# A change to a kernel

A Trainium2 kernel in raw Bass. Each change is traced through the code before it is run; then its result is given, and at the end why.

## The inputs

From the reference program:

~~~python
D_MODEL = 1024
BATCH = 1
SEQ = 256
DEPTH = 2
N_MIXERS = 2
CONV_WIDTH = 3
ATTN_GROUPS = ((128, 1), (512, 4), (2048, 16))
N_GROUPS = len(ATTN_GROUPS)
HEADS_PER_GROUP = 5
HEAD_DIM = 64
ATTN_WIDTH = N_GROUPS * HEADS_PER_GROUP * HEAD_DIM
ROPE_THETA = 10000.0
D_FF = 2816
N_EXPERTS = 8
TOP_K = 2
D_FF_EXPERT = 2816
RMS_EPS = 1e-6
N_EVEN = (DEPTH + 1) // 2
N_ODD = DEPTH // 2
CTX_LEN = 256
GRID_W = 64
N_EVEN_2 = (DEPTH + 1) // 2
N_ODD_2 = DEPTH // 2
EPS = 1e-6
ML_HEADS = 4
ML_DQK = 128
ML_DV = 128
ML_CHUNK = 64
ML_QK_W = ML_HEADS * ML_DQK
ML_W = ML_HEADS * ML_DV
ML_GATES = 4 * ML_HEADS
GLA_HEADS = 4
GLA_DK = 64
GLA_DV = 128
GLA_LR = 16
GLA_TAU = 16.0
GLA_CHUNK = 32
GLA_QK_W = GLA_HEADS * GLA_DK
GLA_W = GLA_HEADS * GLA_DV
MIX_W = ML_W + GLA_W
IN_SIZES = (ML_QK_W, ML_QK_W, ML_W, ML_W, ML_GATES, GLA_QK_W, GLA_QK_W, GLA_W, GLA_W, 2 * GLA_LR)
IN_WIDTH = sum(IN_SIZES)
RW_HEAD = 64
RW_HEADS = D_MODEL // RW_HEAD
RW_DECAY_LR = 64
RW_A_LR = 64
def setup_inputs(seed=0):
    out = dict(first_inputs(seed))
    for name, value in second_inputs(seed + 1).items():
        if name != "x":
            out[name + "_2"] = value
    return out
def setup_inputs(seed=0):
    import zlib
    import numpy as np
    out = dict(_drawn_inputs(seed))
    spreads = {}
    factors = {'ffn_conv_b_2': 6.811,
     'ev_conv_b_2': 33.261,
     'ev_gla_b_2': 4.989,
     'ev_head_g_2': 64.0,
     'rw_w1_2': 8.0,
     'rw_w2_2': 8.0,
     'rw_a0_2': 4.938,
     'rw_a1_2': 5.036,
     'rw_a2_2': 4.935}
    for name, (base, spread) in spreads.items():
        noise = np.random.default_rng([zlib.crc32(name.encode()), seed]).standard_normal(out[name].shape)
        drawn = base * np.exp(spread * noise) if base else spread * noise
        out[name] = jnp.asarray(drawn.astype(out[name].dtype))
    for name, factor in factors.items():
        out[name] = (out[name] * factor).astype(out[name].dtype)
    return out
~~~

## The kernel

This version passes the check below. Parts that the changes do not touch are left out, as marked.

~~~python
import numpy as np
import concourse.bass as bass
from concourse import mybir
F32 = mybir.dt.float32
I32 = mybir.dt.int32
U32 = mybir.dt.uint32
ALU = mybir.AluOpType
ACT = mybir.ActivationFunctionType
AX = mybir.AxisListType
P = 128
D = 1024
KD = D // P
S = 256
T = 2 * S
F = 2816
KF = F // P
# ... lines 17 to 23 left out
LAT = slice(S, T)
CTX = slice(0, S)
GRID_W = 64
# ... lines 27 to 34 left out
    at, out = 0, {}
# ... lines 36 to 46 left out
WIDE = 512
class Signal:
    def __init__(self, nc, name):
        self.sem = nc.alloc_semaphore(name)
        self.base = 0
    def at(self, n):
        return self.base + n
class Share:
    def __init__(self, sem, base):
        self.sem, self.base = sem, base
    def at(self, n):
        return self.base + n
class Link:
    def __init__(self, signal, eng):
        self.s, self.eng, self.n, self.turn, self.per = signal, eng, 0, None, 0
# ... lines 62 to 79 left out
    def close(self):
        self.s.base += self.n
# ... lines 82 to 87 left out
        self.H = sb("H", [P, KD, T])
        self.W = sb("W", [P, 16384])
        self.vec = sb("vec", [P, NVEC])
        self.const = sb("const", [P, NCONST])
# ... lines 92 to 95 left out
        self.ps = nc.alloc_psum_tensor("ps", [P, 8, 512], F32)
# ... lines 97 to 102 left out
        self.hat = sb("hat", [P, 4, P])
        self.reset = sb("reset", [P, 8 * (CH + 1)])
        self.stored = [nc.alloc_semaphore(f"stored_{i}") for i in range(4)]
        self.w_in = [nc.alloc_semaphore(f"weights_in_{i}") for i in range(RING)]
        self.unit = 0
        sig = lambda n: Signal(nc, n)
        self.mm = sig("matmul_done")
# ... lines 110 to 115 left out
        self.dvel = sig("dve_order")
# ... lines 117 to 134 left out
    def v(self, name, i=0, n=1):
        s = VEC[name].start + i
        return self.vec[:, s:s + n]
    def slot(self, u):
        return (self.unit + u) % RING
    def landed(self, u):
        return 16 * ((self.unit + u) // RING + 1)
def weave(units, more, early=0):
    order, v = [(1, i) for i in range(early)], early
# ... lines 144 to 150 left out
    def __init__(self, owner, more=0, seven=0, early=0):
        self.product = {}
        self.units = -(-len(owner) // UT)
        self.order = weave(self.units, more, early)
        self.place = {x: i for i, x in enumerate(self.order)}
        self.unit_done, self.out_done, self.signals, n = [], {}, set(), 0
# ... lines 157 to 172 left out
        self.total = n
    def at(self, u):
        return self.place[0, u]
    def beside(self, u):
        i, last = self.place[0, u] + 1, len(self.order)
        while i < last and self.order[i][0] == 1:
            yield i, self.order[i][1]
            i += 1
# ... lines 181 to 183 left out
def refill(k, sp, unit_done, n_units, turn=None, per=0, total_units=None, ahead=None, first=0):
# ... lines 185 to 194 left out
def gemm(k, pe, n_out, kt, rhs, out, before, signals, first=0, turn=None, rounds=0, plan=None, ada=None, ready=None,
         abreast=1, shared_bank=False, more=None):
    at_first = [o * kt + kk for kk in range(kt) for o in range(abreast)]
    for i in [first + t for t in at_first] + list(range(first + abreast * kt, first + n_out * kt)):
        o, kk = divmod(i - first, kt)
        u, p = divmod(i, UT)
        at = u if plan is None else plan.at(u)
# ... lines 202 to 210 left out
        mm = pe.matmul(out(o), lhsT=k.ring[:, k.slot(at), p * P:(p + 1) * P], rhs=rhs(kk),
                       start=kk == 0 and not (shared_bank and o % 2), stop=kk == kt - 1, skip_group_check=shared_bank)
# ... lines 213 to 218 left out
    def __init__(self, k, groups, c, width, bank, done=None):
        self.k, self.groups, self.c, self.width, self.bank = k, groups, c, width, bank
        self.done = done or k.mm
        self.units = groups * KD // 4
        self.at = 7 if width == 1 else 22
        part = self.at + 32
        first = 0 if width == 1 else 312
# ... lines 226 to 240 left out
class Several:
    def __init__(self, *each):
        self.each = each
        self.units = sum(m.units for m in each)
        self.done = each[0].done if each else None
    def unit(self, pe, place, v):
        for m in self.each:
            if v < m.units:
                return m.unit(pe, place, v)
            v -= m.units
class Filling:
    def __init__(self, k, ada, place):
        self.k, self.ada, self.place, self.given = k, ada, place, 0
        self.done, self.base = ada.done, ada.done.base
        self.done.base += ada.units
# ... lines 256 to 259 left out
    def refill(self, sp, first=0, n=None):
# ... lines 261 to 265 left out
    def wait(self, eng, n=None):
# ... lines 267 to 274 left out
            def unit(u):
                sp.dma_start(k.ring[:, u, :], k.a["weights"][u]).then_inc(k.w_in[u], 16)
            sp.dma_start(k.vec[:, :], k.a["vectors"]).then_inc(vec_in.sem, 16)
            unit(0)
            sp.dma_start(k.X[:, :, LAT], k.a["tokens"][:, :, LAT]).then_inc(k.dma.sem, 16)
# ... lines 280 to 288 left out
        def _(pe):
            pe.wait_ge(k.dvel.sem, 3)
            for v in range(ada.units):
                ada.unit(pe, v, v)
# ... lines 293 to 308 left out
        def _(pool):
            rms.add(pool)
# ... lines 311 to 315 left out
    def __init__(self, k, ada, rows, tail):
        self.k, self.ada, self.rows, self.tail = k, ada, rows, tail
        self.copied, self.turned, self.taken = (k.shared("modulation_" + n, 1) for n in ("copied", "turned", "taken"))
        self.n = ada.width * ada.groups
    def scalar(self, act):
        act.activation(self.rows, self.k.ps[:, self.ada.bank, :], ACT.Copy).then_inc(self.copied.sem, 1)
# ... lines 322 to 332 left out
        link = Link(k.dvel, dve)
# ... lines 334 to 340 left out
        def _(act):
            finish.scalar(act)
        @block.tensor
        def _(pe):
            finish.tensor(pe)
        @block.vector
        def _(dve):
            finish.vector(dve)
def finish1(k, ada, i, rows, late=None):
    def tail(dve, link, columns):
        def add(m, first, n, at):
            link(dve.tensor_tensor(m.rearrange("p (o s h) -> p o s h", s=4, h=1), columns[:, first:first + n],
                                   k.v("mod_b", at, 4 * n).rearrange("p (o s h) -> p o s h", s=4, h=1), ALU.add))
# ... lines 354 to 372 left out
def ada1(k, bank, groups=6, done=None):
    return Modulation(k, groups, 0, 1, bank, done)
def ada2(k, bank, done=None):
# ... lines 376 to 378 left out
    def __init__(self, k, name, blocks, at, squares=KD):
# ... lines 380 to 385 left out
        self.first = True
# ... lines 387 to 409 left out
    def __init__(self, k):
        self.k = k
        self.tiles = [k.W[:, 12288 + S * i:12288 + S * (i + 1)] for i in range(KD)]
        self.squares, self.added, self.sums = (k.shared(f"context_{n}", c) for n, c in (("squares", KD), ("added", KD - 1), ("sums", 1)))
        self.kept = k.sm[:, 420:422]
    def scalar(self, act):
        for i in range(KD):
            act.activation(self.tiles[i], self.k.X[:, i, CTX], ACT.Square).then_inc(self.squares.sem, 1)
# ... lines 418 to 429 left out
    def vector(self, dve):
        dve.wait_ge(self.sums.sem, self.sums.at(1))
        dve.tensor_copy(self.kept, self.k.ps[:, 3, 0:2])
class Beside(Rms):
    def __init__(self, k, cols, sq, total):
        super().__init__(k, "beside", range(cols.start // P, cols.stop // P), 400)
        self.added = k.shared("beside_added", KD - 2)
        n = cols.stop - cols.start
        self.sq, self.total = [x[:, 0:n] for x in sq], total[:, 0:n]
    def square(self, act, o, src):
        if o >= 2:
            act.wait_ge(self.added.sem, self.added.at(max(1, o - 2)))
        act.activation(self.sq[o % 2], src, ACT.Square).then_inc(self.squares.sem, 1)
# ... lines 443 to 459 left out
        self.cols, self.n = cols, n
# ... lines 461 to 465 left out
        at = 2 if o == 0 else o % 2
# ... lines 467 to 502 left out
    def __init__(self, k, cols, scale, shift, rms):
        self.k, self.cols, self.scale, self.shift, self.rms = k, cols, scale, shift, rms
        self.halves = [(h, c) for h, c in enumerate((CTX, LAT)) if c.start >= cols.start and c.stop <= cols.stop]
        self.normed, self.h = k.shared("normed", KD), k.shared("input_ready", KD)
    def tensor(self, pe):
        self.rms.add_tiles(pe)
        self.rms.to_all(pe)
    def vector(self, dve):
        k, cols = self.k, self.cols
        self.rms.invert(dve)
        for i in range(KD):
            dve.tensor_tensor(k.H[:, i, cols], k.X[:, i, cols], k.ps[:, Rms.SPREAD, cols], ALU.mult).then_inc(self.normed.sem, 1)
# ... lines 515 to 522 left out
    def ready(self, eng, i):
        eng.wait_ge(self.h.sem, self.h.at(i + 1))
# ... lines 525 to 528 left out
        self.rms.SPREAD = 7
        self.before, self.Y, self.n = before, Y, cols.stop - cols.start
        self.part, self.changed, self.odd = k.shared("part", KD), k.shared("changed", KD - 3), k.shared("odd_changed", 3)
        self.sums_of_x, self.tail = k.sm[:, 408:412], k.sm[:, 412:416]
    def tensor(self, pe):
        self.before.add_last(pe)
        self.before.to_all(pe)
        self.rms.to_all(pe)
    def vector(self, dve, then=lambda i: None, later=0):
        k, cols, Y, before, rms = self.k, self.cols, self.Y, self.before, self.rms
        own = rms.own
        link = Link(k.dvel, dve)
# ... lines 541 to 548 left out
        both = k.ps[:, Ahead.SUMS, 0:2 * NB].rearrange("p (s b) -> p s b", s=2)
# ... lines 550 to 584 left out
    def pool(self, pool):
        k, cols = self.k, self.cols
        for i in self.BY_POOL:
            pool.wait_ge(self.part.sem, self.part.at(self.PARTS.index(i) + 1))
            pool.tensor_tensor(k.X[:, i, cols], k.X[:, i, cols], self.Y[:, i, 0:self.n], ALU.add).then_inc(self.odd.sem, 1)
# ... lines 590 to 604 left out
        self.before = k.sm[:, 400:404]
        self.six, self.context, self.part = k.sm[:, 402:408], k.sm[:, 420:422], k.sm[:, 416:418]
        self.sums_of_x = k.sm[:, 408:412]
    def tensor(self, pe):
        k, rms = self.k, self.rms
# ... lines 610 to 619 left out
        k, rms, part = self.k, self.rms, self.part
        columns = k.ps[:, Rms.COLUMNS, :]
        link = Link(k.dvel, dve)
        dve.tensor_scalar(rms.r[:, 0:2], self.context, 1.0 / D, EPS, ALU.mult, ALU.add)
        total = self.pairs[0]
# ... lines 625 to 652 left out
        k, rms = self.k, self.rms
# ... lines 654 to 670 left out
    def __init__(self, k, layer, which, cols):
        self.k, self.layer, self.which, self.cols = k, layer, which, cols
        self.g = k.sm[:, 0:16].rearrange("p (t h) -> p t h", h=2)
        self.known = k.shared("gate_known", 1)
        self.halves = [(h, c) for h, c in enumerate((CTX, LAT)) if c.start >= cols.start and c.stop <= cols.stop]
    def vector(self, dve):
        v = 3 * self.which + 2
        dve.tensor_tensor(self.g, self.k.mod2[:, self.layer, v * 8:v * 8 + 8, :],
                          self.k.v("norm_g2", self.layer * 32 + (2 * self.which + 1) * 8, 8).unsqueeze(2).to_broadcast([P, 8, 2]),
                          ALU.mult).then_inc(self.known.sem, 1)
# ... lines 681 to 696 left out
        def _(pe):
            rms.add_tiles(pe)
            rms.to_all(pe)
        @block.scalar
        def _(act):
            rms.take_root(act)
# ... lines 703 to 714 left out
    n_out, h, units = 24, S // 2, 12
# ... lines 716 to 718 left out
    unit_done, out_done, signals, total = p.unit_done, p.out_done, p.signals, p.total
    done = {("C21", 0): 8, ("C12", 0): 8, ("first", 0): 2}
    for n, name in enumerate(("S1", "S3", "S2", "S4")):
        done[name, 1] = n + 1
    for n, name in enumerate(("T1", "T3", "T2", "T4")):
        done[name, 0] = n + 5
# ... lines 725 to 731 left out
    seven = Seven(k, p, k.H[:, :, LAT], S, (n_out + 8) * S, done)
    seven.top = lambda u: Z[:, CONV_ORDER[2 * u], h:S]
    seven.bottom = lambda u: Z[:, CONV_ORDER[2 * u + 1], :]
# ... lines 735 to 738 left out
            sp.dma_start(k.X[:, :, CTX], k.a["tokens"][:, :, CTX]).then_inc(k.dma.sem, 16)
# ... lines 740 to 748 left out
                pe.wait_ge(k.act.sem, k.act.at(done["first", u - 1]))
            def sums_done(u):
                pe.wait_ge(k.dve.sem, k.dve.at(done["S4", u] if u > 1 else done["T4", 0]))
# ... lines 752 to 776 left out
                dve.wait_ge(k.act.sem, k.act.at(done["first", u]))
                dve.wait_ge(k.dve.sem, k.dve.at(done["C12", u]))
# ... lines 779 to 786 left out
            def gated(u):
                outputs(u)
                for i in (2 * u - 16, 2 * u - 15):
                    link.mark(dve.tensor_tensor(tmp[:, i, :], tmp[:, i, :], Z[:, i, :], ALU.mult))
# ... lines 791 to 807 left out
def stage_out_residual(k, x, gate, rms, finishes, context=None):
    nc = k.nc
    unit_done, out_done, signals, total = plan([i // KD for i in range(8 * KD)])
    with nc.Block() as block:
        @block.sync
        def _(sp):
            refill(k, sp, unit_done, U_SQ)
# ... lines 815 to 840 left out
        def _(pool):
            if context:
                context.pool(pool)
            rms.add(pool)
# ... lines 845 to 848 left out
    P1, P6, P7, P5, P2, P4, P3 = range(1, 8)
    FIRST, SEVENTH, FIFTH, SIXTH = 0, 1, 2, 3
    def __init__(self, k, plan, B, n, at, done):
        self.k, self.plan, self.h, self.done = k, plan, n // 2, done
        h = self.h
        self.B = lambda a, b: B[:, 4 * a - 4:4 * a, h * b - h:h * b]
# ... lines 855 to 858 left out
        self.T = [None] + [take(4 * h).rearrange("p (k t) -> p k t", k=4) for _ in range(4)]
        self.S = [take(4 * WIDE).rearrange("p (s n) -> p s n", s=4) for _ in range(2)]
# ... lines 861 to 864 left out
    def quarter(self, u):
        w = self.k.ring[:, self.k.slot(self.plan.at(u)), :]
        return lambda a, b: w[:, WIDE * (2 * a + b - 3):WIDE * (2 * a + b - 2)]
    def bank(self, b):
        return self.k.ps[:, b, 0:self.h]
    def product_done(self, eng, u, n):
        eng.wait_ge(self.k.mm.sem, self.k.mm.at(self.plan.product[u] + n))
# ... lines 872 to 896 left out
    def copy_first(self, act, u):
        self.product_done(act, u, self.P1)
        act.activation(self.x1[u % 2], self.bank(self.FIRST), ACT.Copy).then_inc(self.k.act.sem, 1)
# ... lines 900 to 967 left out
        def _(sp):
            refill(k, sp, unit_done, len(p.order))
# ... lines 970 to 982 left out
            def before_down(o):
                pe.wait_ge(k.dve.sem, k.dve.at(dves if o < 4 else dves + o - 3))
                if o == 7:
                    finish.tensor(pe)
# ... lines 987 to 1013 left out
        def _(pool):
            rms.add(pool)
# ... lines 1016 to 1069 left out
        def _(sp):
            sp.dma_start(pos, k.a["positions"]).then_inc(k.dma.sem, 16)
            refill(k, sp, unit_done, 12)
# ... lines 1073 to 1127 left out
        def _(sp):
            sp.dma_start(mask, k.a["attn_mask"]).then_inc(k.dma.sem, 16)
            fill.refill(sp, 0, 12)
            sp.wait_ge(k.dma.sem, k.dma.at(16))
# ... lines 1132 to 1140 left out
        def _(act):
            act.activation(sin, sin, ACT.Sin).then_inc(k.act.sem, 1)
            act.activation(cos, cos, ACT.Sin).then_inc(k.act.sem, 1)
# ... lines 1144 to 1166 left out
        def _(sp):
            fill.refill(sp, 12, 12)
# ... lines 1169 to 1207 left out
        def _(sp):
            fill.refill(sp, 24)
# ... lines 1210 to 1321 left out
        def _(sp):
            sp.dma_start(k.W[:, 8192:8192 + 4 * S], k.a["scan_mask"]).then_inc(k.dma.sem, 16)
# ... lines 1324 to 1349 left out
        def _(pool):
            pool.iota(moe.columns.bitcast(I32), pattern=[[1, 2 * P]], base=0,
                      channel_multiplier=0).then_inc(k.pool.sem, 1)
# ... lines 1353 to 1542 left out
def stage_experts(k, moe, gate):
# ... lines 1544 to 1556 left out
    with nc.Block() as block:
# ... lines 1558 to 1569 left out
        def _(pe):
# ... lines 1571 to 1611 left out
            for g in range(groups):
                for c in range(CHUNKS):
                    for half in range(2):
                        w = {}
                        for r in ((0, 1, 2), (2, 0, 1))[half]:
# ... lines 1617 to 1623 left out
                            for kk in range(4):
# ... lines 1625 to 1627 left out
                                for e, first, n, at in ROUNDS[r]:
                                    mm = pe.matmul(ps[at:at + n, r, :], lhsT=moe.Hg[:, kt, FIRST * e + first:FIRST * e + first + n],
                                                   rhs=w[e][:, kk * WIDE:(kk + 1) * WIDE], start=kt == 0, stop=kt == KD - 1,
                                                   skip_group_check=True)
# ... lines 1632 to 1641 left out
                for u in range(KF // 2):
                    w = [weights(g, KF + u, e) for e in range(4)]
                    wait(pe, "a", nth(g, u, 2) + 1)
                    for r in ((0, 1, 2), (2, 0, 1))[u % 2]:
                        for f in (2 * u, 2 * u + 1):
                            for half in range(2):
# ... lines 1648 to 1650 left out
                                for e, first, n, to in ROUNDS[r]:
                                    mm = pe.matmul(ps[to:to + n, 3 - 3 * half + r, :], lhsT=moe.A[:, f, r, to:to + n],
                                                   rhs=w[e][:, at:at + 512], start=f == 0, stop=f == KF - 1,
                                                   skip_group_check=True)
# ... lines 1655 to 1688 left out
        def _(dve):
# ... lines 1690 to 1697 left out
            def gated(g):
# ... lines 1699 to 1712 left out
            def take(g, o):
                wait(dve, "given", KD * g + o + 1)
                x = k.X[:, o, LAT]
                dve.scalar_tensor_tensor(x, ps[:, 3 + o % 2, 0:S], gate(o), x, ALU.mult, ALU.add).then_inc(sem["x"].sem, 1)
# ... lines 1717 to 1743 left out
class SecondSlots:
    def __init__(self, k, moe, gate, unit0):
        self.k, self.moe, self.gate, self.unit0 = k, moe, gate, unit0
        self.uses = [len(range(s, EXPERT_UNITS, 4)) for s in range(4)]
        self.side = k.W[:, 8192:16384].rearrange("p (s n) -> p s n", s=4)
    def landed(self, eng, u, t):
        eng.wait_ge(self.k.side_in[u % 4], t * (16 * self.uses[u % 4]) + 16 * (u // 4 + 1))
    def slot(self, t):
        k = self.k
        return Slot(k, self.moe, t, k.mm2, k.act2, k.dve2, lambda u: self.side[:, u % 4, :], lambda eng, u: self.landed(eng, u, t))
    def turns(self, eng, body, last=lambda: None):
        n = eng.value_load(self.moe.n_over[0:1, 0:1], min_val=0, max_val=5)
        with eng.If(n > 0):
            with eng.Fori(0, n) as t:
                body(t)
                eng.wait_ge(self.k.dve2.sem, self.slot(t).value(self.k.dve2, DVE_SLOT))
                last()
    def sync(self, sp):
        k = self.k
        def body(t):
            first = sp.value_load(self.moe.over_unit[0:1, bass.ds(t, 1)], min_val=0, max_val=GROUP_UNITS + 3)
            for u in range(EXPERT_UNITS):
                if u >= 4:
                    sp.wait_ge(k.mm2.sem, self.slot(t).value(k.mm2, MM_UNIT[u - 4]))
# ... lines 1768 to 1770 left out
    def tensor(self, pe):
        self.turns(pe, lambda t: self.slot(t).tensor(pe))
    def scalar(self, act):
        self.turns(act, lambda t: self.slot(t).scalar(act))
    def vector(self, dve):
        self.turns(dve, lambda t: self.slot(t).vector(
            dve, dve.value_load(self.moe.over[0:1, bass.ds(t, 1)], min_val=0, max_val=2 * NE - 1), self.gate))
class Square:
    def __init__(self, k, cols, Y, gate, rms):
        self.k, self.cols, self.Y, self.gate, self.rms = k, cols, Y, gate, rms
        self.n = cols.stop - cols.start
        self.unit_done, self.out_done, self.signals, self.total = plan([i // KD for i in range(8 * KD)])
    def vector(self, dve):
        k = self.k
        link = Link(k.dvel, dve)
        for o in range(KD - 1):
            dve.wait_ge(k.act.sem, k.act.at(o + 1))
            self.rms.cross(dve, link, o, self.Y)
        link.close()
    def scalar(self, act, out, done=lambda o: o):
        k = self.k
        for o in range(8):
            act.wait_ge(k.mm.sem, k.mm.at(self.out_done[done(o)]))
            self.rms.square(act, o, out(o))
            self.gate.out(act, self.Y, o, out(o)).then_inc(k.act.sem, 1)
    def end(self):
        k = self.k
# ... lines 1798 to 1815 stand in the diff
        dve.wait_ge(k.act.sem, k.act.at(f + 1))
        dve.tensor_tensor(A[:, f, :], k.ps[:, (2 * f + 1) % 4, 0:n], conv[:, f % 2, 0:n],
                          ALU.mult).then_inc(k.dve.sem, 1)
    with nc.Block() as block:
        @block.sync
        def _(sp):
            refill(k, sp, unit_done, len(p.order))
        @block.tensor
        def _(pe):
            pre.tensor(pe)
            def before(o):
                if o >= 4:
# ... lines 1828 to 1845 stand in the diff
            gate.vector(dve)
# ... lines 1847 to 1871 stand in the diff
                        ins.then_inc(k.dve.sem, 1)
# ... lines 1873 to 1884 stand in the diff
            rms.add(pool)
        @block.scalar
        def _(act):
            pre.scalar(act)
            for f in range(KF):
                act.wait_ge(k.dve.sem, k.dve.at(conv_done(f)))
                act.activation(conv[:, f % 2, 0:n], conv[:, f % 2, 0:n], ACT.Gelu_apprx_tanh).then_inc(k.act.sem, 1)
            for o in range(8):
                act.wait_ge(k.mm.sem, k.mm.at(out_done[down0 + o]))
                if o == 0:
# ... lines 1895 to 1906 stand in the diff
def up_done(f):
    return 2 * f + 3 if f < KF - 1 else 2 * KF
class Even:
    def __init__(self, k):
        W = k.W
# ... lines 1912 to 1914 left out
        self.gate = t(6144, 8)
# ... lines 1916 to 1918 left out
        self.C = [[W[:, 14864:15376], W[:, 15376:15888]], [k.hat[:, :, :].rearrange("p a b -> p (a b)"), k.reset[:, 0:T]]]
# ... lines 1920 to 1924 left out
        self.rows, self.w2, self.I, self.F, self.e, self.B = (self.gate[:, i, :] for i in range(6))
        self.L = [[free(0), free(1)], [free(2), free(3)]]
def stage_even_project(k, ev, pre, slots):
    nc = k.nc
    n_out = 21
    owner = [i // KD for i in range(n_out * KD)]
    unit_done, out_done, signals, total = plan(owner)
# ... lines 1932 to 1936 left out
    conv = range(1, 9)
# ... lines 1938 to 1941 left out
    with nc.Block() as block:
# ... lines 1943 to 1949 left out
        def _(pe):
# ... lines 1951 to 1957 left out
            def before(o):
                if o == 4:
                    pe.wait_ge(sem["rows"], 1)
                elif 5 <= o < 13:
                    pe.wait_ge(sem["conv"], o - 4)
# ... lines 1963 to 1982 left out
            for u in range(m_units):
                pe.wait_ge(k.w_in[k.slot(U_EV + u)], k.landed(U_EV + u))
# ... lines 1985 to 1998 left out
        def _(dve):
            order = [0]
# ... lines 2001 to 2143 left out
def stage_even_mix(k, ev, done, square):
# ... lines 2145 to 2172 left out
    with nc.Block() as block:
# ... lines 2174 to 2348 left out
        def _(act):
            def decay(n):
                j, l, z = steps[n]
                C, E, D = ev.C[j][z], mx.E[n % 2], mx.D[n % 2]
# ... lines 2353 to 2469 left out
        def _(pool):
# ... lines 2471 to 2481 left out
            def scale(i):
# ... lines 2483 to 2493 left out
        def _(dve):
# ... lines 2495 to 2499 left out
            def initial(j):
                dve.wait_ge(sem["gram"], j + 1)
                for h in range(2):
                    bank = (5 + h) if j == 0 else (7, 3)[h]
# ... lines 2504 to 2521 left out
            def place(n):
# ... lines 2523 to 2546 left out
            def normalise(u):
                h, z = divmod(u, 2)
                dve.wait_ge(sem["av"], u + 1)
                both = ps[:, 2:4, 0:258].rearrange("p a (t c) -> p a t c", t=2)
# ... lines 2551 to 2575 left out
            def gated(i):
                dve.wait_ge(sem["turned"], i + 1)
                o = order[i]
                dve.scalar_tensor_tensor(ev.gate[:, o, :], ps[:, i % 2, :], k.v("headg", o), ev.gate[:, o, :],
                                         ALU.mult, ALU.mult).then_inc(sem["gated"], 1)
# ... lines 2581 to 2614 left out
    square.end()
# ... lines 2616 to 2620 left out
def block2_even(k, slots):
    both = slice(0, T)
# ... lines 2623 to 2625 left out
    Y = k.W[:, 11264:15360].rearrange("p (o t) -> p o t", o=KD)
    free = halves_of(k.W[:, 15360:16384])
    tiles = lambda x: ([x(i) for i in range(3)], [x(i) for i in range(3, 6)])
    beside_square = tiles(lambda i: k.W[:, (3 + i) * T:(4 + i) * T])
    rms = Ahead(k, both, halves_of(k.W[:, 0:2 * T]), k.W[:, 2 * T:3 * T], *beside_square)
    stage_even_mix(k, ev, done, Square(k, both, Y, Gate(k, 0, 0, both), rms))
    ada = ada2(k, 6)
# ... lines 2633 to 2639 stand in the diff
def first_low(k):
    return k.W[:, LOW:LOW + 512]
def stage_rwkv_project(k, pre):
    nc = k.nc
    XX = k.W[:, 0:4096].rearrange("p (o t) -> p o t", o=KD)
    XB = [k.W[:, 4096 * (b + 1):4096 * (b + 2)].rearrange("p (o t) -> p o t", o=KD) for b in range(2)]
    out = k.W[:, 12288:14336].rearrange("p (o t) -> p o t", o=4)
    owner = [i // KD for i in range(27 * KD)]
    unit_done, out_done, signals, total = plan(owner)
    last = [7, 15, 23, 24, 25, 26]
    tokens = lambda n: LAT if n in (0, 5) else slice(0, T)
    rows = S // GRID_W
    place = lambda o: k.ps[:, o // 2, (o % 2) * S:(o % 2) * S + S]
    turned, shifted = k.shared("turned", KD), k.shared("shifted", 2 * KD)
    with nc.Block() as block:
        @block.sync
        def _(sp):
            refill(k, sp, unit_done, 14, ahead=14)
            sp.wait_ge(k.mm.sem, k.mm.at(out_done[last[1]]))
            sp.dma_start(first_low(k), k.a["rw_tiles"][0]).then_inc(k.low_in[0], 16)
        @block.tensor
        def _(pe):
            pre.tensor(pe)
            for n in range(6):
# ... lines 2664 to 2668 left out
                if n == 0:
                    gemm(k, pe, KD, KD, lambda kk: XB[0][:, kk, LAT], place, before, signals, abreast=KD, shared_bank=True,
                         ready=lambda eng, kk: eng.wait_ge(k.dve.sem, k.dve.at(kk + 1)))
# ... lines 2672 to 2675 left out
        def _(dve):
            def shift(i):
                quarter = i // 2
# ... lines 2679 to 2683 left out
                xg, hg = (y[:, LAT].rearrange("p (r c) -> p r c", r=rows) for y in (x, h))
# ... lines 2685 to 2699 left out
            for n in range(1, 6):
                if n >= 2:
                    dve.wait_ge(k.mm.sem, k.mm.at(out_done[last[n - 2]]))
# ... lines 2703 to 2705 left out
        def _(pool):
            pre.pool(pool)
        @block.scalar
        def _(act):
            def then(i):
                pre.ready(act, i)
                act.activation(XX[:, i, :], k.H[:, i, :], ACT.Copy, scale=-1.0).then_inc(turned.sem, 1)
            pre.scalar(act, then)
            for o in range(24):
                act.wait_ge(k.mm.sem, k.mm.at(out_done[o | 1 if o < KD else o]))
# ... lines 2716 to 2718 left out
                act.activation(out[:, o % 4, c], place(o) if o < KD else k.ps[:, o % 4, c], ACT.Copy).then_inc(k.act.sem, 1)
                act.wait_ge(k.act.sem, k.act.at(o + 1))
                act.dma_start(k.a["rkv"][o % 8, :, o // 8, c], out[:, o % 4, c]).then_inc(k.stored[o % 4], 16)
            for o, f in ((24, ACT.Tanh), (25, ACT.Copy)):
                act.wait_ge(k.mm.sem, k.mm.at(out_done[o]))
                act.activation(k.X[:, 2 * (o - 24):2 * (o - 24) + 2, CTX],
                               k.ps[:, o % 4, :].rearrange("p (a t) -> p a t", a=2), f).then_inc(k.act.sem, 1)
            act.wait_ge(k.mm.sem, k.mm.at(out_done[26]))
            act.activation(k.X[:, 5, CTX], k.ps[:, 2, LAT], ACT.Sigmoid).then_inc(k.act.sem, 1)
# ... lines 2728 to 2733 left out
class Scan:
    TILES = 8
    SA, U, Y = (3, 4), (5, 6), 7
    def __init__(self, k):
# ... lines 2738 to 2794 left out
def stage_rwkv(k, square):
# ... lines 2796 to 2798 left out
    E = float(np.exp(-0.5))
# ... lines 2800 to 2808 left out
    LOW_BANK = ((2, 0, 1), (2, 2, 2))
    GRAM, TOK = ((2, 0), (1, 2)), ((1, 2, 0), (0, 1, 2))
# ... lines 2811 to 2820 left out
    with nc.Block() as block:
# ... lines 2822 to 3258 left out
        def _(dve):
# ... lines 3260 to 3268 left out
            order = [0]
# ... lines 3270 to 3339 left out
            for j in range(TILES):
                s, q, n = j - 1, j - 2, j + 1
                ahead, behind = inside(n), inside(q)
# ... lines 3343 to 3396 left out
            square.gate.vector(dve)
# ... lines 3398 to 3405 left out
            square.vector(dve)
    square.end()
def block2_rwkv(k, pre):
    stage_rwkv_project(k, pre)
    Y = k.W[:, 11264:15360].rearrange("p (o t) -> p o t", o=KD)
    free = halves_of(k.W[:, 15360:16384])
    tiles = lambda x: ([x(i) for i in range(3)], [x(i) for i in range(3, 6)])
    beside_square = tiles(lambda i: k.W[:, (3 + i) * T:(4 + i) * T])
    rms = Ahead(k, LAT, halves_of(k.W[:, 0:2 * T]), k.W[:, 2 * T:3 * T], *beside_square)
# ... lines 3415 to 3421 stand in the diff
    first, second, third, fourth = ada1(k, 6, 4), ada1(k, 6, 8), ada1(k, 6), ada1(k, 7, done=k.between)
    fifth = ada2(k, 6, done=k.between)
    beside = lambda at: Beside(k, LAT, halves_of(k.W[:, at:at + 2 * T]), k.W[:, at + 2 * T:at + 3 * T])
    rms = beside(10240)
    stage_start(k, first, rms)
    finish_alone(k, finish1(k, first, 0, k.W[:, 0:WIDE]))
    x = stage_conv_in(k, second, norm1(k, 0, rms))
    finish = finish1(k, second, 1, k.W[:, 0:WIDE], late=0)
    rms = beside(10240)
    stage_out_residual(k, x, gate(0), rms, [finish])
    pre, rms = norm1(k, 1, rms), beside(6144)
    stage_swiglu(k, 1, third, pre, rms, finish1(k, third, 2, k.W[:, 15360:15360 + WIDE]))
    stage_attention(k, norm1(k, 2, rms), Several(fourth, fifth))
    rms = beside(10240)
    finishes = [finish1(k, fourth, 3, k.W[:, 0:WIDE]), finish2(k, fifth, 0, k.W[:, WIDE:2 * WIDE])]
    context = ContextSums(k)
    stage_out_residual(k, k.H[:, :, LAT], gate(2), rms, finishes, context)
# ... lines 3439 to 3465 left out
def woven(own, *more, early=0):
    more = np.concatenate(more)
# ... lines 3468 to 3486 left out
def layout(i):
# ... lines 3488 to 3494 left out
    for g in range(NE // 4):
        e = slice(4 * g, 4 * g + 4)
        up = np.stack([i["moe_w_gate"][0, e], i["moe_w_up"][0, e]], axis=2)
        up = up.reshape(4, 2, 4, P, 2, F // S, S).transpose(5, 1, 0, 3, 2, 4, 6)
# ... lines 3499 to 3519 left out
    rows, bias = np.zeros((D, P), np.float32), np.zeros((P, 1), np.float32)
# ... lines 3521 to 3526 left out
    up = lambda l: np.split(i["ffn_w_up_2"][l], 2, axis=1)
# ... lines 3528 to 3577 left out
def kernel(**inputs):
# ... lines 3579 to 3583 left out
    aps = {n: nc.dram_tensor(n, a.shape, mybir.dt.from_np(a.dtype), kind="ExternalInput").ap() for n, a in arrays.items()}
    aps["out"] = nc.dram_tensor("out", (P, KD, S), F32, kind="ExternalOutput").ap()
# ... lines 3586 to 3589 left out
~~~

## The check

Each version is built for the chip and then run in the instruction-level simulator with its race detector on. The run must end, and the outputs must be finite and agree with the reference within bounds. A version can fail by a data race, a semaphore race, a deadlock, NaN or inf, wrong values, a read of memory that it has not written, or a refusal by the build. The simulator fills memory that was never written with NaN and refuses most reads of bytes that still belong to an earlier tile.

## Change 1, to the kernel above

~~~diff
--- before.py
+++ after.py
@@ -1798,18 +1798,15 @@
         k.mm.base += self.total
         k.act.base += 8
         k.unit += U_SQ
-def stage_conv_ffn(k, layer, cols, Y, ada, pre, rms, finish=None, ahead=True):
+def stage_last_ffn(k, Y, pre, rms):
     nc = k.nc
-    n = cols.stop - cols.start
-    both = n == T
+    layer, cols, n = 1, LAT, S
     A = k.W[:, 0:KF * n].rearrange("p (o t) -> p o t", o=KF)
     conv = k.W[:, 15360:15360 + 2 * T].rearrange("p (b t) -> p b t", b=2)
     owner = [t // KD for t in range(2 * KF * KD)] + [2 * KF + t // KF for t in range(KD * KF)]
-    p = Plan(owner, ada.units, early=min(KD, ada.units))
+    p = Plan(owner)
     unit_done, out_done, signals, total = p.unit_done, p.out_done, p.signals, p.total
     down0 = 2 * KF
-    lat0 = n - S
-    rows = S // GRID_W
     gate = Gate(k, layer, 1, cols)
     def up(dve, f):
         dve.wait_ge(k.mm.sem, k.mm.at(out_done[2 * f + 1]))
@@ -1828,18 +1825,13 @@
                     f = o // 2 - 2
                     pe.wait_ge(k.dve.sem, k.dve.at(conv_done(f) if o % 2 == 0 else up_done(f)))
             gemm(k, pe, down0, KD, lambda kk: k.H[:, kk, cols], lambda o: k.ps[:, o % 4, 0:n], before, signals,
-                 plan=p, ada=ada, ready=pre.ready, abreast=2,
-                 more=(lambda kk: ada.unit(pe, p.place[1, kk], kk)) if ada.units else None)
+                 ready=pre.ready, abreast=2)
             def before_down(o):
                 pe.wait_ge(k.dve.sem, k.dve.at(down0))
                 if o >= 4:
                     pe.wait_ge(k.act.sem, k.act.at(KF + o - 3))
-                if o == 7 and finish:
-                    finish.tensor(pe)
             gemm(k, pe, 8, KF, lambda kk: A[:, kk, :], lambda o: k.ps[:, o % 4, 0:n], before_down,
-                 signals, first=down0 * KD, plan=p, ada=ada)
-            if ahead:
-                rms.add_totals(pe)
+                 signals, first=down0 * KD)
         @block.vector
         def _(dve):
             pre.vector(dve)
@@ -1847,25 +1839,14 @@
             link = Link(k.dvel, dve)
             for f in range(KF):
                 y, x = conv[:, f % 2, 0:n], k.ps[:, (2 * f) % 4, 0:n]
-                w = lambda a, b: k.v("fcw", layer * 9 * KF + (3 * a + b) * KF + f)
+                w = lambda j: k.v("fcw", layer * 9 * KF + j * KF + f)
                 dve.wait_ge(k.mm.sem, k.mm.at(out_done[2 * f]))
                 if f >= 2:
                     dve.wait_ge(k.dve.sem, k.dve.at(up_done(f - 2)))
-                link(dve.tensor_scalar(y, x, w(1, 1), k.v("fcb", layer * KF + f), ALU.mult, ALU.add))
-                taps = []
-                if both:
-                    taps += [(y[:, 1:S], x[:, 0:S - 1], w(1, 0)), (y[:, 0:S - 1], x[:, 1:S], w(1, 2))]
-                yg = y[:, lat0:n].rearrange("p (r c) -> p r c", r=rows)
-                xg = x[:, lat0:n].rearrange("p (r c) -> p r c", r=rows)
-                for dr in (-1, 0, 1):
-                    for dc in (-1, 0, 1):
-                        if dr == 0 and dc == 0:
-                            continue
-                        r0, r1 = max(0, -dr), rows - max(0, dr)
-                        c0, c1 = max(0, -dc), GRID_W - max(0, dc)
-                        taps.append((yg[:, r0:r1, c0:c1], xg[:, r0 + dr:r1 + dr, c0 + dc:c1 + dc], w(dr + 1, dc + 1)))
-                for j, (yo, xo, ww) in enumerate(taps):
-                    ins = dve.scalar_tensor_tensor(yo, xo, ww, yo, ALU.mult, ALU.add)
+                link(dve.tensor_scalar(y, x, w(4), k.v("fcb", layer * KF + f), ALU.mult, ALU.add))
+                taps = [*latent_taps(y, x)]
+                for j, (yo, xo, at) in enumerate(taps):
+                    ins = dve.scalar_tensor_tensor(yo, xo, w(at), yo, ALU.mult, ALU.add)
                     if j < len(taps) - 1:
                         link(ins)
                     else:
@@ -1873,12 +1854,7 @@
                 if f > 0:
                     up(dve, f - 1)
             up(dve, KF - 1)
-            for o in range(KD - 1 if ahead else 0):
-                dve.wait_ge(k.act.sem, k.act.at(KF + o + 1))
-                rms.cross(dve, link, o, Y)
             link.close()
-            if finish:
-                finish.vector(dve)
         @block.gpsimd
         def _(pool):
             pre.pool(pool)
@@ -1895,12 +1871,278 @@
                     act.wait_ge(k.dve.sem, k.dve.at(2 * KF))
                 rms.square(act, o, k.ps[:, o % 4, 0:n])
                 gate.out(act, Y, o, k.ps[:, o % 4, 0:n]).then_inc(k.act.sem, 1)
-                if o == 5 and finish:
+    k.mm.base += total
+    k.act.base += KF + 8
+    k.dve.base += 2 * KF
+    k.unit += len(p.order)
+class Halved(Seven):
+    SIXTH = 4
+    BANKS = ((3, 0, 1), (2, 5, 7))
+    def __init__(self, k, plan, done):
+        self.k, self.plan, self.h, self.done = k, plan, S, done
+        h = S
+        self.B = lambda a, b: k.H[:, 4 * a - 4:4 * a, h * b - h:h * b]
+        tokens = lambda at: k.W[:, at:at + 4 * h].rearrange("p (k t) -> p k t", k=4)
+        self.T = [None, tokens(11264), tokens(12288), self.B(1, 2), tokens(13312)]
+        levels = k.const[:, 3 * P:17 * P]
+        self.S2, self.S3, self.S4 = (levels[:, i * WIDE:(i + 1) * WIDE] for i in range(3))
+        self.x1 = levels[:, 3 * WIDE:3 * WIDE + h]
+        hat = k.hat[:, :, :].rearrange("p a b -> p (a b)")
+        self.u2, self.u3 = hat[:, 0:h], hat[:, h:2 * h]
+        self.c12 = k.reset[:, 0:h]
+        self.up = [k.W[:, 14336 + i * T:14336 + (i + 1) * T] for i in range(2)]
+    def first(self, u):
+        return self.bank(self.BANKS[u % 2][0])
+    def seventh(self, u):
+        return self.bank(self.BANKS[u % 2][1])
+    def fifth(self, u):
+        return self.bank(self.BANKS[u % 2][2])
+    def made(self, eng, name, u):
+        eng.wait_ge(self.k.dve.sem, self.k.dve.at(self.done[name, u]))
+    def products(self, pe, u):
+        k, T, B = self.k, self.T, self.B
+        A = self.quarter(u)
+        place = self.plan.at(u)
+        def product(a, b, out, start, stop):
+            for kk in range(4):
+                mm = pe.matmul(out, lhsT=a[:, kk * P:(kk + 1) * P], rhs=b[:, kk, :], start=start and kk == 0,
+                               stop=stop and kk == 3, skip_group_check=True)
+            mm.then_inc(k.mm.sem, 1)
+        pe.wait_ge(k.w_in[k.slot(place)], k.landed(place))
+        if u >= 3:
+            self.made(pe, "context", u - 2)
+        product(A(1, 1), B(1, 1), self.first(u), True, False)
+        self.made(pe, *(("S2", u) if u > 1 else ("T2", 0)))
+        product(self.S2, T[2], self.bank(self.SIXTH), True, True)
+        if u == 1:
+            self.made(pe, "T3", 0)
+        elif u == 2:
+            self.made(pe, "latents", 0)
+        else:
+            self.made(pe, "C21", u - 2)
+        product(self.S3, T[3], self.seventh(u), True, False)
+        if u == 2:
+            self.made(pe, "A", 0)
+        elif u >= 3:
+            self.made(pe, "C12", u - 2)
+        product(A(2, 1), T[1], self.fifth(u), True, False)
+        pe.wait_ge(k.act.sem, k.act.at(self.done["x1", u]))
+        product(A(1, 2), B(2, 1), self.first(u), False, True)
+        self.made(pe, "U3", u)
+        product(A(2, 2), T[4], self.seventh(u), False, True)
+        self.made(pe, "C22", u)
+        self.made(pe, "S4", u)
+        product(self.S4, B(2, 2), self.fifth(u), False, True)
+    def tokens(self, dve):
+        k, T, B = self.k, self.T, self.B
+        dve.tensor_tensor(T[1], B(1, 2), B(1, 1), ALU.subtract).then_inc(k.dve.sem, 1)
+        self.made(dve, "T1", 0)
+        dve.tensor_tensor(T[2], B(2, 2), T[1], ALU.subtract).then_inc(k.dve.sem, 1)
+        self.made(dve, "T2", 0)
+        dve.tensor_tensor(T[4], B(2, 1), T[2], ALU.subtract).then_inc(k.dve.sem, 1)
+    def over_first(self, dve):
+        dve.tensor_tensor(self.T[3], self.B(2, 2), self.B(1, 2), ALU.subtract).then_inc(self.k.dve.sem, 1)
+    def first_sums(self, dve, u):
+        k, A = self.k, self.quarter(u)
+        place = self.plan.at(u)
+        dve.wait_ge(k.w_in[k.slot(place)], k.landed(place))
+        dve.tensor_tensor(self.S3, A(1, 1), A(2, 1), ALU.subtract).then_inc(k.dve.sem, 1)
+        dve.tensor_tensor(A(2, 1), A(2, 1), A(2, 2), ALU.add).then_inc(k.dve.sem, 1)
+    def second_sum(self, dve, u):
+        A = self.quarter(u)
+        self.made(dve, "S1", u)
+        dve.tensor_tensor(self.S2, A(2, 1), A(1, 1), ALU.subtract).then_inc(self.k.dve.sem, 1)
+    def fourth_sum(self, dve, u):
+        self.made(dve, "S2", u)
+        dve.tensor_tensor(self.S4, self.quarter(u)(1, 2), self.S2, ALU.subtract).then_inc(self.k.dve.sem, 1)
+    def copy_first(self, act, u):
+        self.product_done(act, u, self.P1)
+        if u > 1:
+            self.made(act, "U2", u - 1)
+        act.activation(self.x1, self.first(u), ACT.Copy).then_inc(self.k.act.sem, 1)
+    def second_and_third(self, dve, u):
+        k = self.k
+        self.product_done(dve, u, self.P6)
+        dve.wait_ge(k.act.sem, k.act.at(self.done["x1", u]))
+        dve.tensor_tensor(self.u2, self.bank(self.SIXTH), self.x1, ALU.add).then_inc(k.dve.sem, 1)
+        self.product_done(dve, u, self.P7)
+        self.made(dve, "U2", u)
+        dve.tensor_tensor(self.u3, self.seventh(u), self.u2, ALU.add).then_inc(k.dve.sem, 1)
+    def up_latents(self, dve, u):
+        self.product_done(dve, u, self.P5)
+        self.made(dve, "U3", u)
+        dve.tensor_tensor(self.up[u % 2][:, LAT], self.fifth(u), self.u3, ALU.add).then_inc(self.k.dve.sem, 1)
+    def up_context(self, dve, u):
+        self.product_done(dve, u, self.P4)
+        dve.tensor_tensor(self.up[u % 2][:, CTX], self.seventh(u), self.u2, ALU.add).then_inc(self.k.dve.sem, 1)
+    def latents(self, dve, u):
+        self.product_done(dve, u, self.P3)
+        dve.tensor_tensor(self.c12, self.fifth(u), self.u2, ALU.add).then_inc(self.k.dve.sem, 1)
+def latent_taps(y, x):
+    rows = S // GRID_W
+    yg, xg = (t.rearrange("p (r c) -> p r c", r=rows) for t in (y, x))
+    for dr in (-1, 0, 1):
+        for dc in (-1, 0, 1):
+            if dr == 0 and dc == 0:
+                continue
+            r0, r1 = max(0, -dr), rows - max(0, dr)
+            c0, c1 = max(0, -dc), GRID_W - max(0, dc)
+            yield yg[:, r0:r1, c0:c1], xg[:, r0 + dr:r1 + dr, c0 + dc:c1 + dc], 3 * (dr + 1) + dc + 1
+def context_taps(y, x):
+    return (y[:, 1:S], x[:, 0:S - 1], 3), (y[:, 0:S - 1], x[:, 1:S], 5)
+def stage_both_ffn(k, Y, ada, pre, rms, finish):
+    nc = k.nc
+    layer, cols = 0, slice(0, T)
+    A = k.W[:, 0:KF * T].rearrange("p (o t) -> p o t", o=KF)
+    conv = k.W[:, 15360:15360 + 2 * T].rearrange("p (b t) -> p b t", b=2)
+    owner = [t // KD for t in range(2 * KF * KD)] + [2 * KF + t // KF for t in range(KD * KF)]
+    p = Plan(owner, ada.units, seven=KF, early=KD)
+    unit_done, out_done, signals, total = p.unit_done, p.out_done, p.signals, p.total
+    down0 = 2 * KF
+    gate = Gate(k, layer, 1, cols)
+    tap = lambda f, j: k.v("fcw", layer * 9 * KF + j * KF + f)
+    center, bias = (lambda f: tap(f, 4)), (lambda f: k.v("fcb", layer * KF + f))
+    by_dve = [("S3", 1), ("S1", 1), ("S2", 1), ("S4", 1), ("T1", 0), ("T2", 0), ("T4", 0), ("T3", 0)]
+    by_act = [("center", 0)]
+    for u in range(1, KF):
+        if u > 1:
+            by_dve += [("C12", u - 1), ("S4", u)]
+            by_act += [("center", u - 1)]
+        by_dve += [("latents", u - 1), ("U2", u), ("U3", u)]
+        if u + 1 < KF:
+            by_dve += [("S3", u + 1), ("S1", u + 1)]
+        by_dve += [("C22", u)] + [("S2", u + 1)] * (u + 1 < KF) + [("context", u), ("A", u - 1), ("C21", u)]
+        by_act += [("x1", u), ("gelu", u - 1), ("context_center", u)]
+    by_dve += [("C12", KF - 1), ("latents", KF - 1), ("A", KF - 1)]
+    by_act += [("center", KF - 1), ("gelu", KF - 1)]
+    done = {x: n + 1 for by in (by_dve, by_act) for n, x in enumerate(by)}
+    dves, acts = len(by_dve), len(by_act)
+    seven = Halved(k, p, done)
+    with nc.Block() as block:
+        @block.sync
+        def _(sp):
+            refill(k, sp, unit_done, len(p.order))
+        @block.tensor
+        def _(pe):
+            pre.tensor(pe)
+            gemm(k, pe, 2, KD, lambda kk: k.H[:, kk, cols], lambda o: k.ps[:, o, :], lambda o: None, signals,
+                 plan=p, ada=ada, ready=pre.ready, abreast=2, more=lambda kk: ada.unit(pe, p.place[1, kk], kk))
+            for u in range(1, KF):
+                seven.products(pe, u)
+                for place, v in p.beside(u):
+                    ada.unit(pe, place, v)
+            def before_down(o):
+                if o == 0:
+                    seven.made(pe, "C21", KF - 2)
+                elif o < 4:
+                    seven.made(pe, "A", KF - 1)
+                else:
+                    pe.wait_ge(k.act.sem, k.act.at(acts + o - 3))
+                if o == 7:
+                    finish.tensor(pe)
+            gemm(k, pe, 8, KF, lambda kk: A[:, kk, :], lambda o: k.ps[:, o % 4, :], before_down, signals,
+                 first=down0 * KD, plan=p, ada=ada, ready=lambda eng, kk: seven.made(eng, "A", kk))
+            rms.add_totals(pe)
+        @block.vector
+        def _(dve):
+            link = Link(k.dvel, dve)
+            def taps(name, f, each):
+                for j, (yo, xo, w) in enumerate(each):
+                    ins = dve.scalar_tensor_tensor(yo, xo, tap(f, w), yo, ALU.mult, ALU.add)
+                    if j < len(each) - 1:
+                        link(ins)
+                    else:
+                        ins.then_inc(k.dve.sem, 1)
+            def first_taps():
+                dve.wait_ge(k.act.sem, k.act.at(done["center", 0]))
+                y, x = conv[:, 0, :], k.ps[:, 0, :]
+                taps("latents", 0, [*context_taps(y, x), *latent_taps(y[:, LAT], x[:, LAT])])
+            def of_context(f):
+                dve.wait_ge(k.act.sem, k.act.at(done["context_center", f]))
+                taps("context", f, context_taps(conv[:, f % 2, :], seven.first(f)))
+            def of_latents(f):
+                dve.wait_ge(k.act.sem, k.act.at(done["center", f]))
+                taps("latents", f, [*latent_taps(conv[:, f % 2, LAT], seven.c12)])
+            def gated(f):
+                dve.wait_ge(k.act.sem, k.act.at(done["gelu", f]))
+                if f:
+                    seven.made(dve, "C21", f)
+                up = seven.up[f % 2] if f else k.ps[:, 1, :]
+                dve.tensor_tensor(A[:, f, :], up, conv[:, f % 2, :], ALU.mult).then_inc(k.dve.sem, 1)
+            pre.vector(dve)
+            gate.vector(dve)
+            seven.first_sums(dve, 1)
+            seven.second_sum(dve, 1)
+            seven.fourth_sum(dve, 1)
+            pre.ready(dve, KD - 1)
+            seven.tokens(dve)
+            dve.wait_ge(k.mm.sem, k.mm.at(out_done[1]))
+            seven.over_first(dve)
+            for u in range(1, KF):
+                if u > 1:
+                    seven.latents(dve, u - 1)
+                    seven.fourth_sum(dve, u)
+                    of_latents(u - 1)
+                else:
+                    first_taps()
+                seven.second_and_third(dve, u)
+                if u + 1 < KF:
+                    seven.first_sums(dve, u + 1)
+                seven.up_latents(dve, u)
+                if u + 1 < KF:
+                    seven.second_sum(dve, u + 1)
+                of_context(u)
+                gated(u - 1)
+                seven.up_context(dve, u)
+            seven.latents(dve, KF - 1)
+            of_latents(KF - 1)
+            gated(KF - 1)
+            for o in range(KD - 1):
+                dve.wait_ge(k.act.sem, k.act.at(acts + o + 1))
+                rms.cross(dve, link, o, Y)
+            link.close()
+            finish.vector(dve)
+        @block.gpsimd
+        def _(pool):
+            pre.pool(pool)
+            rms.add(pool)
+        @block.scalar
+        def _(act):
+            def centered(f, out, src):
+                act.activation(out, src, ACT.Identity, scale=center(f), bias=bias(f)).then_inc(k.act.sem, 1)
+            def gelu(f):
+                seven.made(act, "latents", f)
+                y = conv[:, f % 2, :]
+                act.activation(y, y, ACT.Gelu_apprx_tanh).then_inc(k.act.sem, 1)
+            def latents_centered(f):
+                seven.made(act, "C12", f)
+                centered(f, conv[:, f % 2, LAT], seven.c12)
+            pre.scalar(act)
+            act.wait_ge(k.mm.sem, k.mm.at(out_done[0]))
+            centered(0, conv[:, 0, :], k.ps[:, 0, :])
+            for u in range(1, KF):
+                if u > 1:
+                    latents_centered(u - 1)
+                seven.copy_first(act, u)
+                gelu(u - 1)
+                seven.product_done(act, u, seven.P2)
+                if u > 1:
+                    seven.made(act, "A", u - 2)
+                centered(u, conv[:, u % 2, CTX], seven.first(u))
+            latents_centered(KF - 1)
+            gelu(KF - 1)
+            for o in range(8):
+                act.wait_ge(k.mm.sem, k.mm.at(out_done[down0 + o]))
+                if o == 0:
+                    act.wait_ge(k.dve.sem, k.dve.at(dves))
+                rms.square(act, o, k.ps[:, o % 4, :])
+                gate.out(act, Y, o, k.ps[:, o % 4, :]).then_inc(k.act.sem, 1)
+                if o == 5:
                     act.wait_ge(k.mm.sem, k.mm.at(unit_done[p.place[1, ada.units - 1]]))
                     finish.scalar(act)
     k.mm.base += total
-    k.act.base += KF + 8
-    k.dve.base += 2 * KF
+    k.act.base += acts + 8
+    k.dve.base += dves
     k.unit += len(p.order)
 def conv_done(f):
     return 1 if f == 0 else 2 * f
@@ -2633,7 +2875,7 @@
     pre = AfterY(k, both, *parts2(k, 0, 1), rms, Y)
     beside_ffn = tiles(lambda i: k.H[:, 1 + i, :])
     rms = Ahead(k, both, free, k.hat[:, :, :].rearrange("p a b -> p (a b)"), *beside_ffn)
-    stage_conv_ffn(k, 0, both, Y, ada, pre, rms, finish2(k, ada, 1, k.H[:, 0, :]))
+    stage_both_ffn(k, Y, ada, pre, rms, finish2(k, ada, 1, k.H[:, 0, :]))
     return AfterY(k, both, *parts2(k, 1, 0), rms, Y)
 RW_ORDER = (0, 2, 3, 1, 4, 5)
 LOW = 14336
@@ -3415,7 +3657,7 @@
     stage_rwkv(k, Square(k, LAT, Y, Gate(k, 1, 0, LAT), rms))
     pre = AfterY(k, LAT, *parts2(k, 1, 1), rms, Y)
     rms = Beside(k, LAT, free, k.hat[:, :, :].rearrange("p a b -> p (a b)"))
-    stage_conv_ffn(k, 1, LAT, Y, Several(), pre, rms, ahead=False)
+    stage_last_ffn(k, Y, pre, rms)
     stage_last(k, Y, rms)
 def block1(k):
     gate = lambda i: (lambda o: k.mod1[:, i, 16 + o:17 + o])
~~~

### Trace

1. Hunks in order.
 - `stage_conv_ffn` becomes `stage_last_ffn`: layer 1, LAT, n=256, with no ada, no finish and no cross. Its taps move to `latent_taps`.
 - New `Halved`: seven products per weight unit. Banks are (3,0,1) for even u, (2,5,7) for odd u, and 4 for the sixth. Scratch lies in `k.const[3P:17P]`, `k.hat`, `k.reset`, W 11264:15360 and H[0:4, LAT].
 - New `stage_both_ffn`, whose counts come from `by_dve` and `by_act`.
 - The two callers change.

2. Last stage. `Plan(owner)` has no ada, so place equals unit and `gemm` may omit the plan. The removed blocks hung on `both`, `finish`, `ahead` or `ada`, none of them active in the old call. Tap index 3*(dr+1)+dc+1 equals the old 3a+b, and the centre is 4. `conv_done` and `up_done` remain. This hunk changes no values.

3. Does the algebra hold? S1=A21+A22 (in place), S2=S1-A11, S3=A11-A21, S4=A12-S2. T1=B12-B11, T2=B22-T1, T3=B22-B12, and T4=B21-T2 (negated). Products are issued P1, P6, P7, P5, P2, P4, P3, matching `range(1, 8)`. First holds P1+P2=C11. u2=P1+P6, u3=u2+P7, and C22=P5+u3. Seventh then adds A22*(B21-T2), so seventh+u2=C21. Fifth adds S4*B22, so fifth+u2=C12. `quarter` gives columns 0, 512, 1024, 1536: four k-tiles each of outputs 2u and 2u+1. Correct.

4. Do the counts match issue order?
 - DVE start: S3,S1,S2,S4,T1,T2,T4,T3 = 1..8.
 - u=1: latents0=9, U2=10, U3=11, S3(2)=12, S1(2)=13, C22(1)=14, S2(2)=15, context1=16, A0=17, C21(1)=18.
 - u=2: C12(1)=19, S4(2)=20, latents1=21, and so on. The code calls them in that order.
 - u=21 skips the next sums in both list and code; the tail is C12, latents, A.
 - ACT: center0, x1(1), gelu0, context_center1, center1, x1(2), and so on to center21, gelu21. It matches.

5. PSUM reuse.
 - First: P1(3) rewrites bank 2 after `"context", u - 2`. Context(1) waits context_center(1), which follows the x1 copy, so all readers are done.
 - Sixth: S2(u) comes after U2(u-1).
 - Seventh: u=2 takes bank 0 after latents(0), which follows center(0); from u=3 it waits C21(u-2).
 - Fifth: u=2 takes bank 1 after A(0); from u=3 it waits C12(u-2).
 - Within a unit, P2 waits x1, P4 waits U3, and P3 waits C22. No bank is written while DVE or ACT reads it.
 The Trainium skill's PSUM page says `first_mm` clears the whole bank's bits in the quadrants written. Each bank holds one open group here, so no neighbour is lost.

6. Bank 7 also carries the pre-normalisation `SPREAD`. P5(1) to bank 7 follows T3, which DVE issues after `pre.vector`, `pre.ready(dve, KD - 1)` and the first gemm's completion. Banks 4 and 5 are first written after T2, likewise behind `pre.vector`.

7. SBUF overwrites within the loop.
 - S3(u+1) follows U3(u), which waited P7(u). S2(u+1) follows C22(u), after P6(u). S4(u) follows C12(u-1), after P3(u-1).
 - x1(u) waits U2(u-1).
 - `u2`: center(u-1) waits C12(u-1), and DVE waits center(u-1) before U2(u).
 - `up[u % 2]`: A(u-2) is in iteration u-1, and before C22(u) DVE waits U3(u), a later count.
 - `conv[u % 2]`: the context half waits A(u-2); the latent half waits C12(u), later still.
 - `c12`: its readers, center(u-1) and the latent taps, are done before C12(u).

8. Same-engine read-after-write. The vector page warns that DRAIN does not make a dependent read safe. S2 waits S1, S4 waits S2, T2 waits T1, T4 waits T2, U3 waits U2, and C22 waits U3. Taps use `link` between neighbours, and each final tap increments `k.dve`, which gelu waits. Gelu(u-1) waits latents(u-1), which comes after context(u-1), so both halves are complete.

9. T3 overwrites H[0:4, LAT]. T1, the other reader of B12, is covered by the T1 wait in `tokens`; the first gemm, which reads all of H, is covered by `out_done[1]`. The products use B11, B21, B22 and T only. Nothing reads the old B12 later.

10. T1, T2, T4 and `up` cover Y at W 11264:15360, which `pre` still reads, partly on Pool. DVE writes them after H is ready for every i; H is made from X with Y added, and Pool's adds publish `odd`. The connecting waits are in left-out lines. Y is rewritten at the end by ACT after `dves` and the down product, so T and `up` are finished.

11. Can it deadlock? In iteration u DVE needs P3(u-1); PE issued it after C22(u-1) and S4(u-1), both earlier. P6(u) needs S2(u), made in iteration u-1. x1(u) follows center(u-1), which needs C12(u-1), the iteration's first item. `first_sums(u + 1)` needs the next weights before C22(u), so the ring must hold the two units and any ada unit between them. RING is left out, but between two neighbouring weight units the weave has only a few ada units left after the early eight. The ring slot itself is safe: P3, last of a unit, waits S4, DVE's last use of that slot.

12. The down pass. o=0 takes bank 0, last seventh(20)=KF-2, hence the C21 wait; its operands wait A(kk). o=1..3 wait A(21), after all readers of banks 1 to 3. o=4 waits acts+1. ACT's o=0 waits `dves`, so the squares over conv, the total in `hat` and the tiles in H follow the last DVE read. ACT reaches `finish.scalar` at o=5, before PE's o=7.

13. `link` is now created before `pre.vector`, which uses its own Link on `k.dvel`. Does the base go stale? `Link` stores the signal, `close` adds to `self.s.base`, and `Signal.at` reads the base when called. It does not.

14. Engine operands: Identity takes [P,1] scale and bias, which the scalar page allows. Pool gains no new instruction. `levels` is 14*128=1792=3*512+256 columns, an exact fit. Whether const blocks 3..16 are needed later is decided in left-out lines. `hat` and `reset` are already scratch in `Even.C`.

15. Forecast: the traced counts and reuses close. The riskiest new accesses are the fifth bank's double use, closed by `self.made(pe, "C22", u)`, and the const scratch, whose later readers are not printed. A pass is expected, with the residual risk in wrong values from const.

Verdict before the run: it passes the check (chance of passing: 73 in 100).

### Result

The version passed the check. It also gave the right result on a Trainium2 chip.

## Why change 1 passed

A near version failed with a data race:

~~~text
RaceCondition: Single-core race (core 0)
READ(W) without proper synchronization with prior op WRITE(W) which is DVE instruction #1220, but this READ is only synchronized with DVE instructions through #1217.
Prior Instruction I-14212 : DVE TensorTensor wait:S[dve_done]>=402 out=[dt.float32@W_set+12288:[[16384, 128], [1, 1024]]] in=[dt.float32@H_set+2304:[[4096, 128], [512, 4], [1, 256]], dt.float32@W_set+11264:[[16384, 128], [1, 1024]]] op=AluOpType.subtract  update:S[dve_done]++1
[cut]
~~~

From that version to this one:

~~~diff
--- before.py
+++ after.py
@@ -1913,5 +1913,5 @@
             self.made(pe, "context", u - 2)
         product(A(1, 1), B(1, 1), self.first(u), True, False)
-        self.made(pe, "S2", u)
+        self.made(pe, *(("S2", u) if u > 1 else ("T2", 0)))
         product(self.S2, T[2], self.bank(self.SIXTH), True, True)
         if u == 1:
~~~

The delicate place is the first weight unit. `product(self.S2, T[2], self.bank(self.SIXTH), True, True)` reads two DVE results, and `by_dve` opens S3, S1, S2, S4, T1, T2, T4, T3, numbered 1 to 8. So S2 is 3 and T2 is 6. The line `self.made(pe, *(("S2", u) if u > 1 else ("T2", 0)))` waits for 6 at u = 1; since all these increments come from DVE in that order, it covers S2 too. From u = 2 the S2 wait is 15 or more, already past T2.

The near version waited `("S2", u)` for every u, so at u = 1 only for 3. Its message fits. The prior DVE subtract writes `W_set+12288`, which is T[2], from `H_set+2304`, which is B(2, 2), and T1 at 11264. Its wait for 402 is T1, count 5, so the base is 397. Instruction #1217 is three before #1220, as S2 is three before T2. The cut message does not print the reader. In the printed lines T[2] is read only by T4, which waits for T2, and by the sixth product, whose later units wait for 15 or more, so a reader held only to S2 is the sixth product of unit 1. The deciding rule, from the message and code: a wait on a DVE count covers only the writes up to that count.

The trace in hindsight. The forecast was right, but the sixth product's wait for T[2] was never tested. Step 4 numbered S2 and T2 correctly as 3 and 6, and step 6 used the T2 wait only for "Banks 4 and 5 are first written after T2". Step 15 named the fifth bank and const as riskiest; the near version broke at T[2]. Steps resting on left-out lines or a guess: 10 on the waits connecting Pool's adds, 11 on RING and "only a few ada units left", 13 on how `Link` uses its signal, 14 on later const readers. The passing run settles these for the checker, and the chip gave the right result.

To carry over. When products read operands made by another engine in a hand-counted order, check each operand's count against the wait before it, the first trip separately: a wait for one operand need not cover another made later.
